# A change to a kernel

A Trainium2 kernel in raw Bass. Each change is traced through the code before it is run; then its result is given, and at the end why.

## The inputs

From the reference program:

~~~python
D_MODEL = 1024
BATCH = 1
SEQ = 512
DEPTH = 1
CHUNK = 64
Q_BLOCK = 128
N_MEM = 256
HEAD_DIM = 64
A_HEADS = 4
A_QK_DIM = HEAD_DIM
A_V_DIM = 2 * HEAD_DIM
B_HEADS = 8
B_DIM = HEAD_DIM
B_LEFT_CHUNKS = 8
B_BAND = B_LEFT_CHUNKS + 1
REL_CLIP = 128
C_HEADS = 4
C_DIM = 128
D_FF = 2816
ROPE_THETA = 10000.0
EPS = 1e-6
NEG = -1e30
N_BRANCH = 3
A_Q = A_HEADS * 2 * A_QK_DIM
A_V = A_HEADS * A_V_DIM
B_W = B_HEADS * B_DIM
C_W = C_HEADS * C_DIM
BRANCH_W = 512
IN_COLS = 2 * A_Q + A_V + 3 * B_W + C_W
_first_inputs = first_inputs
_narrow_inputs = first_inputs
MEM_LEN = 256
NSA_HEADS = 16
NSA_KV_GROUPS = 4
NSA_HPG = NSA_HEADS // NSA_KV_GROUPS
CMP_LEN = 32
CMP_STRIDE = 16
CMP_HIDDEN = 256
SEL_BLOCK = 64
SEL_TOPK = 8
WINDOW = 512
ROPE_THETA_2 = 500000.0
ROPE_DIM = HEAD_DIM // 4
RNN_WIDTH = D_MODEL
RNN_BLOCKS = 16
RNN_BLOCK_DIM = RNN_WIDTH // RNN_BLOCKS
CONV_WIDTH = 4
RGLRU_C = 8.0
XATTN_HEADS = 4
XATTN_WIDTH = XATTN_HEADS * HEAD_DIM
D_FF_2 = 4 * D_MODEL
def setup_inputs(seed=0):
    out = dict(first_inputs(seed))
    for name, value in second_inputs(seed + 1).items():
        if name != "x":
            out[name + "_2"] = value
    return out
def setup_inputs(seed=0):
    import zlib
    import numpy as np
    out = dict(_drawn_inputs(seed))
    spreads = {}
    factors = {'mem_2': 8.0,
     'g_mix_2': 8.0,
     'w_in_2': 8.0,
     'cmp_pos_k_2': 8.0,
     'cmp_pos_v_2': 64.0,
     'w_cmp_k1_2': 8.0,
     'w_cmp_k2_2': 8.0,
     'w_cmp_v1_2': 8.0,
     'w_cmp_v2_2': 8.0,
     'conv_w_2': 64.0,
     'conv_b_2': 64.0,
     'w_rg_a_2': 64.0,
     'b_rg_a_2': 64.0,
     'w_rg_i_2': 64.0,
     'b_rg_i_2': 64.0,
     'rg_lambda_2': 64.0,
     'g_mem_2': 8.0,
     'w_mem_kv_2': 8.0,
     'w_xo_2': 8.0,
     'w_o_2': 8.0,
     'g_mlp_2': 64.0,
     'g_final_2': 8.062,
     'w_up_2': 6.456,
     'w_down_2': 5.896}
    for name, (base, spread) in spreads.items():
        noise = np.random.default_rng([zlib.crc32(name.encode()), seed]).standard_normal(out[name].shape)
        drawn = base * np.exp(spread * noise) if base else spread * noise
        out[name] = __import__('jax').numpy.asarray(drawn.astype(out[name].dtype))
    for name, factor in factors.items():
        out[name] = (out[name] * factor).astype(out[name].dtype)
    return out
~~~

## The kernel

This version passes the check below. Parts that the changes do not touch are left out, as marked.

~~~python
import math
from contextlib import ExitStack
import numpy as np
import concourse.bass as bass
from concourse import mybir
F32 = mybir.dt.float32
F32R = mybir.dt.float32r
ACT = mybir.ActivationFunctionType
ALU = mybir.AluOpType
AX = mybir.AxisListType
P = 128
T = 512
TT = T // P
D = 1024
DC = D // P
MEM = 256
# ... lines 17 to 52 left out
        at, n = CST_COLS[name]
# ... lines 54 to 81 left out
def build(nc, a, out):
    ctx = ExitStack()
    with ctx:
        sem = lambda name: ctx.enter_context(nc.semaphore(name))
# ... lines 86 to 104 left out
        hH = place("hH", [P, DC, T], F32R)
        hL = place("hL", [P, DC, T], F32R)
        wraw = [place(f"wraw{s}", [P, 2048]) for s in range(2)]
        whi = [place(f"whi{s}", [P, 2048], F32R) for s in range(2)]
        wlo = [place(f"wlo{s}", [P, 2048], F32R) for s in range(2)]
        mk_at = top[0]
        mkT = place("mkT", [P, 4, MEM])
# ... lines 112 to 128 left out
        oas = place("oas", [P, 3, 4, TT])
# ... lines 130 to 138 left out
        oa_junk = place("oa_junk", [P, T], at=S_at + 10240)
        def C(name):
# ... lines 141 to 145 left out
        ident = C("ident")
        rb_at = CST_COLS["cosA"][0]
        Rb = cst[:, rb_at:rb_at + T]
# ... lines 149 to 162 left out
        oT = place("oT", [P, 12, T])
# ... lines 164 to 171 left out
        QT = place("QT", [P, 4, T])
        KT = place("KT", [P, 4, T])
# ... lines 174 to 186 left out
        kcv = place("kcv", [P, 4, T])
# ... lines 188 to 212 left out
        kT2 = place("kT2", [P, 4, T])
# ... lines 214 to 217 left out
        ngT = place("ngT", [48, T], at=S_at)
        qx = place("qx", [P, 2, T])
# ... lines 220 to 229 left out
        ps = [ctx.enter_context(nc.psum_tensor(f"ps{b}", [P, T], F32)) for b in range(8)]
# ... lines 231 to 234 left out
        w_lo = [sem(f"w_lo{s}") for s in range(2)]
        slot0_used = sem("slot0_used")
        mm_full = [sem(f"mm_full{b}") for b in range(8)]
        mm_free = [sem(f"mm_free{b}") for b in range(8)]
# ... lines 239 to 245 left out
        turn_full, turn_free = sem("turn_full"), sem("turn_free")
        def rows(w):
            return w.rearrange("(c p) n -> p c n", p=P)
        def cols_of(w, base, step, n=256):
            return lambda i: rows(w)[:, :, bass.ds(i * step + base, n)]
        stages = {}
        count = {"k": 0, "b": [0] * 8, "s0": 0}
        def stage(name, its, src, shp, banks, rel):
            stages[name] = dict(its=its, src=src, shp=shp, k0=count["k"], m0=list(count["b"]), rel=rel,
                                s0=count["s0"], name=name)
            count["k"] += its
            for b in banks:
                count["b"][b] += its
            if rel[0] is None:
                count["s0"] += its
# ... lines 261 to 273 left out
        W2 = a["w_in_2"][0]
# ... lines 275 to 280 left out
        for n in range(3):
            wb = a["w_branch"][0, n]
            stage(f"gate{n}", 4, [cols_of(a["w_gate"][0], 1024 * n, 256), cols_of(wb, 0, 256)],
# ... lines 284 to 286 left out
        quad_stage("kc", 1, W2, 1024)
        quad_stage("gr", 2, W2, 3632)
        quad_stage("xr", 2, W2, 2608)
        quad_stage("m1", 2, W2, 4912 + 1024)
# ... lines 291 to 297 stand in the diff
        quad_stage("wo2", 2, a["w_o_2"][0], 0)
        for half in range(2):
            quad_stage(f"mu{half}", 4, a["w_up_2"][0], 2048 * half)
# ... lines 301 to 318 left out
        G0, at = {}, 0
# ... lines 320 to 322 left out
        PREP, ta, ca = {}, 0, 0
# ... lines 324 to 328 left out
        red0, at = {}, 0
# ... lines 330 to 343 left out
        lam_sum, lam_exp, y_done, y1_done, y2_done, merged = (sem(x) for x in ("lam_sum", "lam_exp", "y_done", "y1_done", "y2_done", "merged"))
# ... lines 345 to 348 left out
        attn_at = {}
# ... lines 350 to 355 left out
        s_full, s_taken, s_masked, s_exp, s_norm = (sem(x) for x in ("s_full", "s_taken", "s_masked", "s_exp", "s_norm"))
        t_full, t_free, pv_done, o_free = (sem(x) for x in ("t_full", "t_free", "pv_done", "o_free"))
        bias_ready, pair_ready = sem("bias_ready"), sem("pair_ready")
        oa_sq, oa_sd, oa_ready = (sem(x) for x in ("oa_sq", "oa_sd", "oa_ready"))
        S_RING, T_RING, PV_RING, O_RING = 4, 2, 3, 2
# ... lines 361 to 366 left out
        def _(sp):
# ... lines 368 to 375 left out
            for S in stages.values():
                def body(i, S=S):
                    for s in range(2):
                        if S["k0"]:
                            sp.wait_ge(w_lo[s], i + S["k0"])
# ... lines 381 to 396 left out
        def _(pool):
# ... lines 398 to 404 left out
            for h in range(8 + 2):
                if h >= 2:
                    b = bias4[(h - 2) % 4]
                    if h < 6:
                        pool.wait_ge(o_free, O_RING + attn_at["B"]["O0"])
                    else:
                        pool.wait_ge(s_masked, attn_at["B"]["S0"] + 8 * ((h - 4) // 2))
                    pool.wait_ge(bias_in[h % 2], 16 * (h // 2))
                    pool.tensor_tensor(b[:, :], bias_raw[:, h % 2, :], C("mask_chunk"), ALU.add).then_inc(bias_ready, 1)
# ... lines 414 to 446 left out
            pool.wait_ge(y1_done, DC)
# ... lines 448 to 451 left out
            pool.wait_ge(pv_done, PV_RING + attn_at["X"]["M0"])
# ... lines 453 to 456 left out
        class Order:
            def __init__(self, eng, sem_):
                self.eng, self.sem, self.n, self.i, self.per = eng, sem_, 0, None, 0
# ... lines 460 to 476 left out
        def full(S, b, i):
            return i + (S["m0"][b] + 1)
        def free_before(S, b, i):
            return i + (S["m0"][b] + 1)
        def free_after(S, b, i):
            return i + (S["m0"][b] + 2)
        def act_split(act, S, s, i):
            if S["name"] == LAST and isinstance(i, int) and i == S["its"] - 1:
                return
            act.wait_ge(w_raw[s], i * 16 + 16 * (S["k0"] + 2))
            if S["rel"][s] is None:
                act.wait_ge(slot0_used, i + (S["s0"] + 1))
            else:
                act.wait_ge(mm_full[S["rel"][s]], full(S, S["rel"][s], i))
            act.activation(whi[s][:, :], wraw[s][:, :], ACT.Copy).then_inc(w_hi[s], 1)
        def dve_split(dve, S, s, i):
            if S["name"] == LAST and isinstance(i, int) and i == S["its"] - 1:
                return
            dve.wait_ge(w_hi[s], i + (S["k0"] + 2))
            dve.tensor_tensor(wlo[s][:, :], wraw[s][:, :], f32(whi[s][:, :]), ALU.subtract).then_inc(w_lo[s], 1)
# ... lines 497 to 507 left out
        def lag_of(kind):
            return 4 if kind in "ANX" else 3
        def width(kind, m, qt):
            if m == "c":
                return 4 * NC32
            return MEM if kind in ("C", "X") else P * (qt + 1)
        def turned(kind, t):
            return kind != "A" or t % 2 == 1
        def turn_no(kind, t):
            return t // 2 if kind == "A" else t
        def last_of_map(kind, t):
            if kind == "A":
                return t // 8 if t % 8 == 7 else None
            if kind == "C":
                return t // 4 if t % 4 == 3 else None
            if kind == "N":
# ... lines 524 to 537 stand in the diff
                self.turned = turned(kind, t)
                self.u = i * A["turns"] + A["T0"] + turn_no(kind, t)
                self.tbank = ps[self.u % 2]
                apart = 2 if kind == "N" else 1
                ends = [x for x in range(t, A["n"], apart) if last_of_map(kind, x) is not None]
                self.map = last_of_map(kind, ends[0])
                self.ends_map = ends[0] == t
                self.M = i * A["maps"] + A["M0"] + self.map
                group = self.map if kind in ("A", "C") else self.map % 2 if kind == "N" else 0
                self.g = group
                self.G = i * A["groups"] + A["O0"] + group
                self.obank = ps[2 + self.G % 2]
                place_ = self.map // 2 if kind == "N" else 0 if kind in ("A", "C") else self.map
                self.starts_group = place_ == 0
                self.ends_group = place_ == {"N": 8, "B": 3, "X": 3}.get(kind, 0)
            def pt(self):
                if not paired(self.kind):
                    return PT[self.M % 2]
                if self.m == "c":
                    return PTc[2 * self.g:2 * self.g + 2]
                ring = PTr if self.kind == "B" else PTr2
                return [ring[:, self.M % 4, h, :] for h in range(2)]
            def pt_free(self):
# ... lines 561 to 571 stand in the diff
                    for q in range(TT):
                        mm = pe.matmul(e.bank[:, q * NC32:(q + 1) * NC32], q_of(e, q), k_of(e, NC32), start=True, stop=True)
# ... lines 574 to 580 stand in the diff
                    for q in range(TT):
                        mm = pe.transpose(e.tbank[0:NC32, q * P:(q + 1) * P], e.Sm[:, q * NC32:(q + 1) * NC32], ident)
                else:
                    for kc in range(e.n // P):
                        mm = pe.transpose(e.tbank[:, kc * P:(kc + 1) * P], e.Sm[:, kc * P:(kc + 1) * P], ident)
                mm.then_inc(t_full, 1)
            def values(e):
                pe.wait_ge(t_free, e.u + T_RING + 1)
                if e.starts_group:
                    pe.wait_ge(o_free, e.G + 1)
                v_of(e, e.pt(), e.obank).then_inc(pv_done, 1)
            for slot in range(0, len(seq) + lag, 2):
                for s in (slot, slot + 1):
                    if s <= last:
# ... lines 595 to 601 stand in the diff
        def act_attention(act, names, o_to):
            seq, lag = steps(names)
            last = len(seq) - 1
            for slot in range(len(seq) + lag - 1):
                if slot <= last:
                    e = seq[slot]
# ... lines 608 to 610 left out
                    else:
# ... lines 612 to 614 left out
                        act.activation(e.Sm[:, 0:e.n], e.Sm[:, 0:e.n], ACT.Exp, bias=st[:, 8 + e.c:9 + e.c],
                                       scale=-1.0, accum_out=st[:, 12 + e.c:13 + e.c]).then_inc(s_exp, 1)
# ... lines 617 to 629 left out
                        dst = dst[:, 0:nk, e.qt * P:(e.qt + 1) * P]
                    act.activation(dst, src, ACT.Copy).then_inc(t_free, 1)
                for te in ((t - 4, t - 3, t - 2, t - 1, t) if t == last else (t - 4,)):
                    if te < 0 or not (seq[te].ends_map and seq[te].ends_group):
# ... lines 634 to 647 stand in the diff
            last = len(seq) - 1
            for slot in range(len(seq) + 1):
                if slot <= last:
                    e = seq[slot]
                    s_, n = e.Sm, e.n
                    dve.wait_ge(s_full, e.s + 1)
                    if e.m == "c":
                        order(dve.tensor_tensor(s_[:, 0:n], e.bank[:, 0:n], C("mask_cmp"), ALU.add))
                        v = s_[:, 0:n].rearrange("p (q k) -> p q k", q=TT)
                        order(dve.tensor_reduce(st[:, 32:36], v, AX.X, ALU.max))
# ... lines 658 to 696 left out
        def attention_over(eng, name):
            A = attn_at[name]
            eng.wait_ge(t_free, T_RING + A["T0"] + A["its"] * A["turns"])
            eng.wait_ge(o_free, O_RING + A["O0"] + A["its"] * A["groups"])
        def mm3(pe, o, lh, ll, rh, rl, start, stop):
            pe.matmul(o, lh, rh, start=start, stop=False)
            pe.matmul(o, lh, rl, start=False, stop=False)
            return pe.matmul(o, ll, rh, start=False, stop=stop)
        def pe_cols(pe, S, banks, rh, rl, ready, n=T, fresh=False, between={}):
            def body(i, chunks_outside=False):
                for s in range(2):
                    nk, nc_ = S["shp"][s]
                    pe.wait_ge(w_lo[s], i + (S["k0"] + 1))
# ... lines 710 to 713 left out
                    if chunks_outside and s == 0:
                        for b in banks[s]:
                            pe.wait_ge(mm_free[b], free_before(S, b, i))
                        for kc in range(nk):
                            ready(pe, s, kc)
                            for g, b in enumerate(banks[s]):
                                mm = product(g, b, kc)
                                if kc == nk - 1:
                                    mm.then_inc(mm_full[b], 1)
# ... lines 723 to 725 left out
                    for g, b in enumerate(banks[s]):
                        pe.wait_ge(mm_free[b], free_before(S, b, i))
# ... lines 728 to 731 left out
                        mm.then_inc(mm_full[b], 1)
# ... lines 733 to 744 left out
        def pe_toks(pe, S, i, lh, ll, ready, tiles=TT, fresh=False, between={}):
            for s in range(2):
                pe.wait_ge(w_lo[s], i + (S["k0"] + 1))
                outside = fresh and s == 0
                for n in range(4 * tiles):
                    k, t = (n // tiles, n % tiles) if outside else (n % 4, n // 4)
                    if s == 0 and k == 0:
                        pe.wait_ge(mm_free[t], free_before(S, t, i))
# ... lines 753 to 758 left out
                    if kc == 7:
                        mm.then_inc(mm_full[t], 1)
# ... lines 761 to 775 left out
        def pe_spread(pe, n, bank):
            pe.wait_ge(diag_ready, n)
            pe.matmul(ps[bank][:, :], ones[:, :], diag[:, :, :].rearrange("p a b -> p (a b)"), start=True, stop=True).then_inc(rr_full, 1)
# ... lines 779 to 786 left out
        def pe_turn(pe, name, cols, nchunks, tiles=TT, src=None):
            t0, c0 = PREP[name]
            if name == "m2":
                pe.wait_ge(mm_free[1], free_after(stages["m2"], 1, 0))
# ... lines 791 to 794 left out
            for c in range(nchunks):
                if c0 + c >= 4:
                    pe.wait_ge(turn_free, c0 + c - 3)
# ... lines 798 to 805 stand in the diff
                if s == 0 or kc >= 4:
                    pe.wait_ge(h_lo, 8 * j + kc + 1)
            return ready
# ... lines 809 to 828 left out
        def pv_a(e, src, ob):
# ... lines 830 to 841 left out
        def pv_b(e, src, ob):
            return pv_pair(ob, e.map, e.map + 1, lambda h, kc: Vt[:, kc, e.i * P + HD * h:e.i * P + HD * h + HD], src)
        def pv_c(e, src, ob):
# ... lines 845 to 848 left out
        def pv_nx(e, src, ob):
# ... lines 850 to 859 left out
        def rows_of(n):
            return slice(HD * n, HD * n + HD)
        def toks(q):
            return slice(q * P, (q + 1) * P)
# ... lines 864 to 893 left out
        def _(pe):
# ... lines 895 to 923 left out
            pe.wait_ge(turn_free, 6)
            pe_norm(pe, "ffn1")
            pe_ffn(pe, 1, "ffn1")
            pe_toks(pe, stages["aq"], 0, hH, hL, hset_ready("mix"), fresh=True,
                    between={("chunk", 2): lambda: pe_sums(pe, "mix")})
            pe_spread(pe, NORM["mix"] + 1, 5)
            pe_toks(pe, stages["ak"], 0, hH, hL, no_wait)
# ... lines 931 to 939 stand in the diff
            pe_toks(pe, stages["bk"], 0, hH, hL, no_wait)
# ... lines 941 to 953 stand in the diff
                    if s == 1:
                        pe_.wait_ge(o_lo, 4 * n + kc + 1)
                pe_cols(pe, stages[f"gate{n}"], QUAD,
                        lambda i, s, kc, n=n: hH[:, kc, :] if s == 0 else oH[n % 2][:, kc, :],
                        lambda i, s, kc, n=n: hL[:, kc, :] if s == 0 else oL[n % 2][:, kc, :], ready)
# ... lines 959 to 970 left out
            pe_cols(pe, stages["m1"], QUAD, hh, hl, no_wait)
            for n in range(2):
                pe_toks(pe, stages["q"], n, hH, hL, no_wait)
                if n:
                    pe_turn(pe, "q0", k2_cols, 4)
            pe_toks(pe, stages["ksv"], 0, hH, hL, no_wait)
            pe_turn(pe, "q1", k2_cols, 4)
# ... lines 978 to 1002 stand in the diff
                return q2[rows_of(e.h // 2), 4 * int(e.name[1]) + 2 * e.i + e.h % 2, toks(q)]
            def k_of(e, n):
                if e.kind == "X":
# ... lines 1006 to 1012 stand in the diff
            for s in range(2):
                pe.wait_ge(w_lo[s], S["k0"] + 1)
                for g in range(4):
                    b = 4 * s + g
                    pe.wait_ge(mm_free[b], free_before(S, b, 0))
                    for kc in range(2):
                        pe.wait_ge(ox_lo, kc + 1)
                        at = kc * 512 + g * P
                        mm = mm3(pe, ps[b][:, :], whi[s][:, at:at + P], wlo[s][:, at:at + P], oxH[:, kc, :], oxL[:, kc, :], kc == 0, kc == 1)
                    mm.then_inc(mm_full[b], 1)
# ... lines 1023 to 1042 left out
        def act_hset(act, name, src_ready, src):
            j = HSET[name]
            for c in range(DC):
                src_ready(c)
                act.activation(hH[:, c, :], src(c), ACT.Copy).then_inc(h_hi, 1)
# ... lines 1048 to 1055 left out
        def act_hi(act, name, c):
            act.activation(hH[:, c, :], xT[:, c, :], ACT.Copy, scale=gain_of(name, c)).then_inc(h_hi, 1)
        def act_sq(act, j, c, i=0):
            act.wait_ge(sq_used, i * 2 + (8 * j + c + 1))
            act.activation(sqb[c % 2][:, :], xT[:, i * 2 + c, :], ACT.Square).then_inc(sq_ready, 1)
        def act_ffn_up(act, n, half):
            S = stages[f"up{n}{half}"]
            g0 = G0[f"{n}{half}"]
            def body(i):
                for g in range(2):
                    if n == 2:
                        act.wait_ge(mm_free[g], free_after(S, g, i))
                        act.activation(act_t[g][:, :], act_t[g][:, :], ACT.Silu).then_inc(silu_done, 1)
                    else:
                        act.wait_ge(mm_full[g], full(S, g, i))
                        act.wait_ge(mm_free[2 + g], free_before(S, 2 + g, i))
                        act.activation(act_t[g][:, :], ps[g][:, :], ACT.Silu).then_inc(mm_free[g], 1)
                act_split(act, S, 0, i)
                for g in range(2):
                    act.wait_ge(mm_free[2 + g], free_after(S, 2 + g, i))
# ... lines 1076 to 1078 left out
        def act_down(act, key, j=None, nxt=None):
            pair = j == NORM["final"]
            S = stages[key]
            def body(i):
                for s in range(2):
                    act_split(act, S, s, i)
                    if j is not None:
                        act.wait_ge(mm_free[2 * s], free_after(S, 2 * s, i))
                        if pair:
                            for m in range(2):
                                act.wait_ge(sq_used, i * 4 + (8 * j + 2 * s + m + 1))
                                gain = {"scale": vec[:, bass.ds(i * 2 + (VEC_COLS["final_norm"][0] + s), 1)]} if m else {}
                                act.activation(sqb[m][:, :], xT[:, i * 2 + s, :], ACT.Square, **gain).then_inc(sq_ready, 1)
# ... lines 1092 to 1100 left out
        def act_quad(act, name, evac, after=None):
            S = stages[name]
            def body(i):
                for b in range(4):
                    act.wait_ge(mm_full[b], full(S, b, i))
                    evac(i, b)
                    if b % 2 == 1:
                        act_split(act, S, b // 2, i)
                if after:
                    after(i)
            loop(act, S["its"], body)
        def act_tok_norm(act, name, tiles, heads, tkb):
# ... lines 1113 to 1118 left out
            for t in range(tiles):
                r = {} if name == "mk" else {"scale": st[:, 4 + t:5 + t]}
                act.wait_ge(mm_full[t], full(S, t, 0))
                if r0 + t >= 2:
                    act.wait_ge(tok_red, r0 + t - 1)
                act.activation(sqb[t % 2][:, :], ps[t][:, :], ACT.Square, **r).then_inc(tok_sq, 1)
# ... lines 1125 to 1133 left out
        def act_turned(act, name, n, dst, scale=1.0, w=T):
            _, c0 = PREP[name]
            for c in range(n):
                act.wait_ge(turn_full, c0 + c + 1)
                act.activation(dst(c), ps[4 + (c0 + c) % 4][:, 0:w], ACT.Copy, scale=scale).then_inc(turn_free, 1)
        def act_plain_toks(act, name, i, dst, tiles=TT, src=lambda t: ps[t][:, :], r_at=None):
            S = stages[name]
            for t in range(tiles):
                r = {} if r_at is None else {"scale": st[:, r_at + t:r_at + t + 1]}
                act.wait_ge(mm_full[t], full(S, t, i))
# ... lines 1144 to 1146 left out
        def _(act):
# ... lines 1148 to 1158 left out
            for s in range(2):
                act.wait_ge(w_raw[s], 16)
                act.activation(whi[s][:, :], wraw[s][:, :], ACT.Copy).then_inc(w_hi[s], 1)
# ... lines 1162 to 1174 left out
            for t in range(MT):
                act.wait_ge(mm_full[t], full(S, t, 0))
# ... lines 1177 to 1187 left out
            for n, name in enumerate(("aq", "ak")):
                act_split(act, stages[name], 0, 0)
                if n:
                    act_turned(act, "aq", 4, lambda c: QT[:, c, :])
                act_tok_norm(act, name, TT, 8, tk)
            act_split(act, stages["av"], 0, 0)
# ... lines 1194 to 1199 stand in the diff
                act_split(act, stages[name], 0, 0)
                if n:
                    act_turned(act, "bq", 4, lambda c: QT[:, c, :], gs[:, 1:2])
                act_tok_norm(act, name, TT, 8, tk)
                if n == 0:
                    act_turned(act, "oa", 4, lambda c: oT[:, c, :], gs[:, 0:1])
            act_split(act, stages["bv"], 0, 0)
            act_plain_toks(act, "bv", 0, lambda t: Vt[:, t, :], r_at=4)
            act_turned(act, "bk", 4, lambda c: KT[:, c, :], V("b_k"))
            act_attention(act, ["B"], lambda e: oT[:, e.i + 4, :])
# ... lines 1210 to 1213 left out
            def split_o(n):
                if n == 2:
                    act.wait_ge(mm_full[3], full(stages["gate0"], 3, 3))
                for c in range(4):
                    act.activation(oH[n % 2][:, c, :], oT[:, 4 * n + c, :], ACT.Copy).then_inc(o_hi, 1)
            act.wait_ge(o_free, O_RING + attn_at["C"]["O0"] + 4)
            act.wait_ge(turn_free, PREP["cq"][1] + 4)
            split_o(0)
            split_o(1)
            for n in range(3):
                S = stages[f"gate{n}"]
                def body(i, S=S, n=n):
                    for g in range(2):
                        act.wait_ge(mm_free[g], free_after(S, g, i))
# ... lines 1228 to 1238 left out
            def resid_evac(name, j, nxt):
                S = stages[name]
                def evac(i, b):
                    act.wait_ge(mm_free[b], free_after(S, b, i))
                    act.wait_ge(sq_used, 8 * j + 4 * i + b + 1)
                    act.activation(sqb[b % 2][:, :], xT[:, 4 * i + b, :], ACT.Square).then_inc(sq_ready, 1)
# ... lines 1245 to 1255 left out
            def g_evac(i, b):
                act.wait_ge(mm_free[b], free_after(stages["gr"], b, i))
# ... lines 1258 to 1284 left out
                act.activation(rg[:, c, :], rg[:, c, :], ACT.Tanh, scale=sp8[:, 7, c:c + 1]).then_inc(rg_t, 1)
            def gate_evac(name):
                def evac(i, b):
                    n = 4 * i + b
# ... lines 1289 to 1301 stand in the diff
                               src=lambda t: ps[t][:, :].rearrange("p (g j d) -> p g j d", g=2, j=4), r_at=76)
            for n, name in enumerate(("ksv", "kwv")):
                S = stages[name]
                act_split(act, S, 0, 0)
                if n == 0:
                    act_turned(act, "q1", 4, lambda c: q2[:, 4 + c, :], 0.125)
                for t in range(TT):
                    act.wait_ge(mm_full[t], full(S, t, 0))
                    r = st[:, 76 + t:77 + t]
                    act.activation(tk2[:, t, 256 * n:256 * n + 256], ps[t][:, 0:256], ACT.Copy, scale=r)
                    act.activation(v2[:, t, 256 * n:256 * n + 256], ps[t][:, 256:512], ACT.Copy, scale=r).then_inc(mm_free[t], 1)
# ... lines 1313 to 1325 stand in the diff
            act_quad(act, "m0", gate_evac("m0"))
            S = stages["xo"]
            for s in range(2):
                for g in range(4):
                    b = 4 * s + g
                    act.wait_ge(mm_full[b], full(S, b, 0))
                    act.activation(yx[:, b, :], ps[b][:, :], ACT.Copy).then_inc(mm_free[b], 1)
                act_split(act, S, s, 0)
            last_gate = gate_evac("m2g")
# ... lines 1335 to 1347 left out
            for half in range(2):
                S = stages[f"mu{half}"]
                def body(i, S=S, half=half):
                    g0 = 16 * half
                    k0 = G0[f"m{half}"]
                    for b in range(4):
                        act.wait_ge(mm_free[b], free_after(S, b, i))
                        act.activation(gH[:, i * 4 + b, :], act_t[b % 2][:, :], ACT.Square).then_inc(g_hi, 1)
                        act.wait_ge(g_lo, i * 4 + (k0 + b - 1))
                        act.activation(prod[b % 2][:, :], act_t[b % 2][:, :], ACT.Square).then_inc(g_prod, 1)
# ... lines 1358 to 1384 left out
        def dve_lo(dve, j, c, src):
            dve.wait_ge(h_hi, 8 * j + c + 1)
            dve.tensor_tensor(hL[:, c, :], src, f32(hH[:, c, :]), ALU.subtract).then_inc(h_lo, 1)
# ... lines 1388 to 1400 left out
        def dve_ffn_up(dve, n, half):
            S = stages[f"up{n}{half}"]
            g0 = G0[f"{n}{half}"]
            def body(i):
                if n == 2:
                    for g in range(2):
                        dve.wait_ge(mm_full[g], full(S, g, i))
                        dve.wait_ge(mm_free[2 + g], free_before(S, 2 + g, i))
                        dve.tensor_tensor(act_t[g][:, :], ps[g][:, :], Rb, ALU.mult).then_inc(mm_free[g], 1)
                dve_split(dve, S, 0, i)
                for g in range(2):
                    dve.wait_ge(mm_full[2 + g], full(S, 2 + g, i))
                    if n == 2:
                        dve.wait_ge(silu_done, i * 2 + (g0 - G0["20"] + g + 1))
                    else:
                        dve.wait_ge(mm_free[g], free_after(S, g, i))
# ... lines 1417 to 1422 left out
        def dve_down(dve, order, key, scale, nxt=None, factor=False):
            S = stages[key]
            def body(i):
                for s in range(2):
                    dve.wait_ge(mm_full[2 * s], full(S, 2 * s, i))
# ... lines 1428 to 1498 left out
        def _(dve):
# ... lines 1500 to 1524 left out
            for s in range(2):
                dve.wait_ge(w_hi[s], 1)
                dve.tensor_tensor(wlo[s][:, :], wraw[s][:, :], f32(whi[s][:, :]), ALU.subtract).then_inc(w_lo[s], 1)
# ... lines 1528 to 1562 left out
            def after_turns(name, v=None):
                dve.wait_ge(turn_free, PREP[name][1] + 4)
                if v:
                    dve.wait_ge(mm_free[3], free_after(stages[v], 3, 0))
# ... lines 1567 to 1570 left out
            dve.wait_ge(o_free, O_RING + attn_at["B"]["O0"])
            for h in range(4):
                v = oT[:, h, :].rearrange("p (q d) -> p q d", q=TT)
                dve.tensor_tensor(v, v, oas[:, 2, h, :].unsqueeze(2).broadcast_to([P, TT, P]), ALU.mult).then_inc(oa_ready, 1)
# ... lines 1575 to 1585 left out
            def split_o(n):
                for c in range(4):
                    dve.wait_ge(o_hi, 4 * n + c + 1)
                    dve.tensor_tensor(oL[n % 2][:, c, :], oT[:, 4 * n + c, :], f32(oH[n % 2][:, c, :]), ALU.subtract).then_inc(o_lo, 1)
            split_o(0)
            split_o(1)
            for n in range(3):
                S = stages[f"gate{n}"]
                def body(i, S=S, n=n):
                    for g in range(2):
                        dve.wait_ge(mm_full[g], full(S, g, i))
                        dve.wait_ge(mm_free[2 + g], free_before(S, 2 + g, i))
                        dve.tensor_tensor(sg[g][:, :], ps[g][:, :], Rb, ALU.mult).then_inc(mm_free[g], 1)
                    dve_split(dve, S, 0, i)
                    for g in range(2):
                        dve.wait_ge(mm_full[2 + g], full(S, 2 + g, i))
# ... lines 1602 to 1605 left out
                        if n:
                            dve.wait_ge(mm_free[2 + g], free_after(S, 2 + g, i))
# ... lines 1608 to 1619 left out
            def resid(name, nxt):
                S = stages[name]
                def work(i, b):
                    dve.wait_ge(mm_full[b], full(S, b, i))
# ... lines 1624 to 1644 left out
            for m, at in enumerate((76, 4)):
                if m:
                    dve.wait_ge(rr_full, j + 1)
                dve.tensor_tensor(diag[:, :, :], ident.unsqueeze(1).broadcast_to([P, TT, P]),
# ... lines 1649 to 1661 stand in the diff
                for k in range(16):
                    if m and not k:
                        dve.wait_ge(cmp_h, 2)
                    dve.tensor_scalar(RB[:, k, :, :], Z[m][:, :, 2 * k:2 * k + 16 * (NCMP - 1) + 1:16],
                                      V("pos_k" if m == 0 else "pos_v", k), None, ALU.add).then_inc(cmp_rb, 1)
            dve.wait_ge(spilled, 16)
            def g_scale(i, b):
                dve.wait_ge(mm_full[b], full(stages["gr"], b, i))
                dve.tensor_tensor(gg[:, 4 * i + b, :], ps[b][:, :], Rb, ALU.mult).then_inc(mm_free[b], 1)
# ... lines 1671 to 1691 left out
            def conv(i, b):
                c = 4 * i + b
                dve.wait_ge(mm_full[b], full(stages["xr"], b, i))
                dve.tensor_tensor(xp[c % 2][:, 3:T + 3], ps[b][:, :], Rb, ALU.mult).then_inc(mm_free[b], 1)
                dve.wait_ge(mm_free[b], free_after(stages["xr"], b, i))
# ... lines 1697 to 1726 left out
            def scaled_gate(name, used, merge):
                def work(i, b):
                    c = 4 * i + b
                    dve.wait_ge(mm_full[b], full(stages[name], b, i))
                    if c >= 2:
                        dve.wait_ge(merged, used + c - 1)
                    dve.tensor_tensor(sgm[c % 2][:, :], ps[b][:, :], Rb, ALU.mult).then_inc(mm_free[b], 1)
                    if c:
                        dve.wait_ge(merge_done, used + c)
                        merge(c - 1)
                dve_quad(dve, name, work)
                dve.wait_ge(merge_done, used + DC)
# ... lines 1739 to 1750 stand in the diff
            for s in range(2):
                dve_split(dve, stages["ksv"], s, 0)
# ... lines 1753 to 1773 stand in the diff
            def merge(used, src, last):
                def work(c):
                    dve.tensor_tensor(src[:, c, :], src[:, c, :], sgm[c % 2][:, :], ALU.mult).then_inc(merged, 1)
                    dve.wait_ge(merged, used + c + 1)
# ... lines 1778 to 1797 left out
            for half in range(2):
                S = stages[f"mu{half}"]
                def body(i, S=S, half=half):
                    g0 = 16 * half
                    k0 = G0[f"m{half}"]
# ... lines 1803 to 1805 left out
                    for b in range(4):
                        dve.wait_ge(mm_full[b], full(S, b, i))
                        dve.wait_ge(g_prod, i * 4 + (g0 + b + 1))
                        dve.scalar_tensor_tensor(act_t[b % 2][:, :], ps[b][:, :], 0.0, Rb, ALU.max, ALU.mult).then_inc(mm_free[b], 1)
# ... lines 1810 to 1829 left out
        at, n = VEC_COLS[name]
# ... lines 1831 to 1848 left out
    at = np.clip(np.arange(P)[:, None] + T - P - np.arange(T)[None, :], -P, P) + P
# ... lines 1850 to 1863 left out
~~~

## The check

Each version is built for the chip and then run in the instruction-level simulator with its race detector on. The run must end, and the outputs must be finite and agree with the reference within bounds. A version can fail by a data race, a semaphore race, a deadlock, NaN or inf, wrong values, a read of memory that it has not written, or a refusal by the build. The simulator fills memory that was never written with NaN and refuses most reads of bytes that still belong to an earlier tile.

## Change 1, to the kernel above

~~~diff
--- before.py
+++ after.py
@@ -291,7 +291,7 @@
         tok_stage("q", 2, W2, 0)
         tok_stage("ksv", 1, W2, 1536)
         tok_stage("kwv", 1, W2, 2048)
-        stage("qx", 1, [cols_of(W2, 4656, 0), cols_of(W2, 2560, 0, 48)], [(8, 256), (8, 48)], range(4), [1, 2])
+        stage("qx", 1, [cols_of(W2, 2560, 0, 48), cols_of(W2, 4656, 0)], [(8, 48), (8, 256)], range(4), [2, 1])
         quad_stage("m0", 2, W2, 4912)
         stage("xo", 1, [cols_of(a["w_xo_2"][0], 0, 0, 512), cols_of(a["w_xo_2"][0], 512, 0, 512)], [(2, 512)] * 2, range(8), [3, 7])
         quad_stage("m2g", 2, W2, 4912 + 2048)
@@ -524,14 +524,14 @@
                 return t // 4 * 2 + t % 2 if t % 4 >= 2 else None
             return t // 2 if t % 2 == 1 else None
         class Step:
-            def __init__(self, name, i, t, k):
+            def __init__(self, name, i, t, k, bank0):
                 A = attn_at[name]
                 self.name, self.kind, self.i, self.k = name, name[0], i, k
                 kind = self.kind
                 self.h, self.m, self.qt = step_of(kind, t)
                 self.first = t == 0
                 self.s = i * A["n"] + A["S0"] + t
-                self.bank, self.c = ps[4 + self.s % 4], self.s % 4
+                self.bank, self.c = ps[4 + (bank0 + k) % 4], self.s % 4
                 ring = Sm[0:4] + Sm[5:6] if kind == "B" else Sm[0:lag_of(kind) + 2]
                 self.Sm = ring[k % len(ring)]
                 self.n = width(kind, self.m, self.qt)
@@ -561,11 +561,13 @@
                 return self.M + PV_RING - (3 if paired(self.kind) else 1)
         def steps(names):
             at = [(n, i, t) for n in names for i in range(attn_at[n]["its"]) for t in range(attn_at[n]["n"])]
-            return [Step(n, i, t, k) for k, (n, i, t) in enumerate(at)], lag_of(names[0])
-        def pe_attention(pe, names, q_of, k_of, v_of):
+            bank0 = PREP[{"A": "ak", "B": "bk", "C": "cq", "N0": "kk"}[names[0]]][1]
+            return [Step(n, i, t, k, bank0) for k, (n, i, t) in enumerate(at)], lag_of(names[0])
+        def pe_attention(pe, names, q_of, k_of, v_of, turn, chunk_of):
             seq, lag = steps(names)
             last = len(seq) - 1
             def score(e):
+                pe.wait_ge(turn_free, PREP[turn][1] + max(chunk_of(e), min(e.k, 3)) + 1)
                 if e.s >= S_RING:
                     pe.wait_ge(s_masked, e.s + 1 - S_RING)
                 if e.m == "c":
@@ -574,7 +576,7 @@
                 else:
                     mm = pe.matmul(e.bank[:, 0:e.n], q_of(e, e.qt), k_of(e, e.n), start=True, stop=True)
                 mm.then_inc(s_full, 1)
-            def turn(e):
+            def turned_over(e):
                 pe.wait_ge(s_norm, e.s + 1)
                 pe.wait_ge(t_free, e.u + 1)
                 if e.m == "c":
@@ -595,7 +597,7 @@
                         score(seq[s])
                 for t in (slot - lag, slot + 1 - lag):
                     if 0 <= t <= last and seq[t].turned:
-                        turn(seq[t])
+                        turned_over(seq[t])
                     for te in ((t - 2, t - 1, t) if t == last else (t - 2,) if t < last else ()):
                         if te >= 0 and seq[te].ends_map:
                             values(seq[te])
@@ -634,14 +636,6 @@
                         continue
                     e = seq[te]
                     act.wait_ge(pv_done, e.M + PV_RING + 1)
-                    if e.kind == "A":
-                        head = 2 * e.i + e.g
-                        if head:
-                            act.wait_ge(oa_sq, head)
-                        for q in range(TT):
-                            sq = act.activation(oa_junk[:, q * P:(q + 1) * P], e.obank[:, q * P:(q + 1) * P], ACT.Square,
-                                                accum_out=oas[:, 0, head, q:q + 1])
-                        sq.then_inc(oa_sq, 1)
                     act.activation(o_to(e), e.obank[:, :], ACT.Copy).then_inc(o_free, 1)
         def dve_attention(dve, order, names, mask_of, gate_of=None):
             seq, lag = steps(names)
@@ -798,8 +792,6 @@
                 for t in range(tiles):
                     mm = pe.transpose(ps[4 + (c0 + c) % 4][:, t * P:(t + 1) * P], cols(t, c), ident)
                 mm.then_inc(turn_full, 1)
-        def turns_over(name):
-            nc.tensor.wait_ge(turn_free, PREP[name][1] + 4)
         def hset_ready(name):
             j = HSET[name]
             def ready(pe, s, kc):
@@ -931,9 +923,8 @@
             pe_turn(pe, "aq", tk_cols, 4)
             pe_toks(pe, stages["av"], 0, hH, hL, no_wait)
             pe_turn(pe, "ak", tk_cols, 4)
-            turns_over("ak")
             pe_attention(pe, ["A"], lambda e, q: QT[rows_of(e.m), e.i * 2 + e.h, toks(q)],
-                         lambda e, n: KT[rows_of(e.m), e.i * 2 + e.h, 0:n], pv_a)
+                         lambda e, n: KT[rows_of(e.m), e.i * 2 + e.h, 0:n], pv_a, "ak", lambda e: 2 * e.i + e.h)
             attention_over(pe, "A")
             pe_toks(pe, stages["bq"], 0, hH, hL, no_wait)
             pe_turn(pe, "oa", lambda t, c: oT[:, c, t * P:(t + 1) * P], 4)
@@ -941,13 +932,13 @@
             pe_turn(pe, "bq", tk_cols, 4)
             pe_toks(pe, stages["bv"], 0, hH, hL, no_wait)
             pe_turn(pe, "bk", tk_cols, 4)
-            turns_over("bk")
-            pe_attention(pe, ["B"], lambda e, q: QT[rows_of(e.h), e.i, toks(q)], lambda e, n: KT[rows_of(e.h), e.i, 0:n], pv_b)
+            pe_attention(pe, ["B"], lambda e, q: QT[rows_of(e.h), e.i, toks(q)], lambda e, n: KT[rows_of(e.h), e.i, 0:n], pv_b,
+                         "bk", lambda e: e.i)
             attention_over(pe, "B")
             pe_toks(pe, stages["cq"], 0, hH, hL, no_wait)
             pe_turn(pe, "cq", tk_cols, 4)
-            turns_over("cq")
-            pe_attention(pe, ["C"], lambda e, q: QT[:, e.i * 2 + e.h, toks(q)], lambda e, n: mkT[:, e.i * 2 + e.h, 0:n], pv_c)
+            pe_attention(pe, ["C"], lambda e, q: QT[:, e.i * 2 + e.h, toks(q)], lambda e, n: mkT[:, e.i * 2 + e.h, 0:n], pv_c,
+                         "cq", lambda e: 2 * e.i + e.h)
             attention_over(pe, "C")
             for n in range(3):
                 def ready(pe_, s, kc, n=n):
@@ -978,25 +969,25 @@
             pe_toks(pe, stages["kwv"], 0, hH, hL, no_wait)
             S = stages["qx"]
             pe.wait_ge(w_lo[0], S["k0"] + 1)
+            pe.wait_ge(mm_free[2], free_before(S, 2, 0))
+            for kc in range(DC):
+                mm = mm3(pe, ps[2][0:48, :], whi[0][:, kc * 48:(kc + 1) * 48], wlo[0][:, kc * 48:(kc + 1) * 48],
+                         hH[:, kc, :], hL[:, kc, :], kc == 0, kc == 7)
+            mm.then_inc(mm_full[2], 1)
+            pe.wait_ge(w_lo[1], S["k0"] + 1)
             for g in range(2):
                 pe.wait_ge(mm_free[g], free_before(S, g, 0))
                 for kc in range(DC):
                     at = kc * 256 + g * P
-                    mm = mm3(pe, ps[g][:, :], whi[0][:, at:at + P], wlo[0][:, at:at + P], hH[:, kc, :], hL[:, kc, :], kc == 0, kc == 7)
+                    mm = mm3(pe, ps[g][:, :], whi[1][:, at:at + P], wlo[1][:, at:at + P], hH[:, kc, :], hL[:, kc, :], kc == 0, kc == 7)
                 mm.then_inc(mm_full[g], 1)
-            pe.wait_ge(w_lo[1], S["k0"] + 1)
-            pe.wait_ge(mm_free[2], free_before(S, 2, 0))
-            for kc in range(DC):
-                mm = mm3(pe, ps[2][0:48, :], whi[1][:, kc * 48:(kc + 1) * 48], wlo[1][:, kc * 48:(kc + 1) * 48],
-                         hH[:, kc, :], hL[:, kc, :], kc == 0, kc == 7)
-            mm.then_inc(mm_full[2], 1)
+                if g == 0:
+                    pe.wait_ge(mm_free[2], free_after(S, 2, 0))
+                    pe.wait_ge(mm_free[3], free_before(S, 3, 0))
+                    for t in range(TT):
+                        mm = pe.transpose(ps[3][:, t * 48:(t + 1) * 48], ngT[:, t * P:(t + 1) * P], ident[0:48, 0:48])
+                    mm.then_inc(mm_full[3], 1)
             pe_turn(pe, "kk", k2_cols, 4)
-            pe.wait_ge(mm_free[2], free_after(S, 2, 0))
-            pe.wait_ge(mm_free[3], free_before(S, 3, 0))
-            for t in range(TT):
-                mm = pe.transpose(ps[3][:, t * 48:(t + 1) * 48], ngT[:, t * P:(t + 1) * P], ident[0:48, 0:48])
-            mm.then_inc(mm_full[3], 1)
-            turns_over("kk")
             def q_of(e, q):
                 if e.kind == "X":
                     return qx[rows_of(e.h), e.i, toks(q)]
@@ -1006,7 +997,8 @@
                     return m2kT[rows_of(e.h), e.i, 0:n]
                 aa = int(e.name[1])
                 return kcT[rows_of(e.h // 2), aa, :] if e.m == "c" else kT2[rows_of(e.h // 2), (2 if e.m == "w" else 0) + aa, 0:n]
-            pe_attention(pe, ["N0", "N1", "X"], q_of, k_of, pv_nx)
+            pe_attention(pe, ["N0", "N1", "X"], q_of, k_of, pv_nx, "kk",
+                         lambda e: 3 if e.kind == "X" else {"c": 0, "s": 0, "w": 2}[e.m] + int(e.name[1]))
             attention_over(pe, "X")
             pe_cols(pe, stages["m0"], QUAD, hh, hl, no_wait)
             S = stages["xo"]
@@ -1194,6 +1186,14 @@
             act_plain_toks(act, "av", 0, lambda t: Vt[:, t, :], r_at=4)
             act_turned(act, "ak", 4, lambda c: KT[:, c, :])
             act_attention(act, ["A"], lambda e: oT[:, 2 * e.i + e.g, :])
+            act.wait_ge(o_free, O_RING + attn_at["A"]["O0"] + 4)
+            for head in range(4):
+                if head:
+                    act.wait_ge(oa_sq, head)
+                for q in range(TT):
+                    sq = act.activation(oa_junk[:, q * P:(q + 1) * P], oT[:, head, q * P:(q + 1) * P], ACT.Square,
+                                        accum_out=oas[:, 0, head, q:q + 1])
+                sq.then_inc(oa_sq, 1)
             act.wait_ge(oa_sq, 4)
             act.activation(oas[:, 1, :, :], oas[:, 0, :, :], ACT.Sqrt, bias=eps[:, 0:1], scale=1.0 / P).then_inc(oa_sd, 1)
             for n, name in enumerate(("bq", "bk")):
@@ -1289,13 +1289,14 @@
                     act.wait_ge(mm_free[b], free_after(stages[name], b, i))
                     act.activation(sgm[n % 2][:, :], sgm[n % 2][:, :], ACT.Sigmoid).then_inc(merge_done, 1)
                 return evac
-            act_quad(act, "m1", gate_evac("m1"))
             for c in range(DC):
                 act.wait_ge(rg_m2, c + 1)
                 act.activation(rg[:, c, :], rg[:, c, :], ACT.Sqrt).then_inc(rg_mult, 1)
-            act.wait_ge(y1_done, DC)
+            act_quad(act, "m1", gate_evac("m1"))
             for n in range(2):
                 act_split(act, stages["q"], 0, n)
+                if n == 0:
+                    act.wait_ge(y1_done, DC)
                 if n:
                     act_turned(act, "q0", 4, lambda c: q2[:, c, :], 0.125)
                 act_plain_toks(act, "q", n, lambda t: tk2[:, t, :].rearrange("p (j g d) -> p g j d", g=2, j=4),
@@ -1313,13 +1314,13 @@
                 act_split(act, S, 1, 0)
             S = stages["qx"]
             act_split(act, S, 0, 0)
-            act_turned(act, "kk", 4, lambda c: kT2[:, c, :])
             act.wait_ge(mm_full[3], full(S, 3, 0))
             act.activation(ng[:, :, :], ps[3][:, 0:192].rearrange("p (q n) -> p q n", q=TT), ACT.Sigmoid).then_inc(mm_free[3], 1)
-            act_split(act, S, 1, 0)
+            act_turned(act, "kk", 4, lambda c: kT2[:, c, :])
             act.wait_ge(qz_zero, 4)
             act_attention(act, ["N0", "N1", "X"],
                           lambda e: ox[:, e.i, :] if e.kind == "X" else yn[:, 4 * int(e.name[1]) + 2 * e.g + e.i, :])
+            act_split(act, S, 1, 0)
             act.wait_ge(o_free, O_RING + attn_at["X"]["O0"] + 2)
             for c in range(2):
                 act.activation(oxH[:, c, :], ox[:, c, :], ACT.Copy).then_inc(ox_hi, 1)
@@ -1649,13 +1650,13 @@
                                   st[:, at:at + 4].unsqueeze(2).broadcast_to([P, TT, P]), ALU.mult).then_inc(diag_ready, 1)
             dve_spread(dve, order, j + 1)
             def k_evac(i, b):
-                dve.wait_ge(mm_full[b], full(stages["kc"], b, i))
-                dve.tensor_tensor(kcv[:, b, :], ps[b][:, :], Rb, ALU.mult).then_inc(mm_free[b], 1)
-                if b == 1:
+                if b == 2:
                     dve.wait_ge(rr_full, j + 2)
                     for c in range(DC):
                         dve.scalar_tensor_tensor(xT[:, c, :], xT[:, c, :], V("final_norm", c), ps[6][:, :],
                                                  ALU.mult, ALU.mult).then_inc(h_tmp, 1)
+                dve.wait_ge(mm_full[b], full(stages["kc"], b, i))
+                dve.tensor_tensor(kcv[:, b, :], ps[b][:, :], Rb, ALU.mult).then_inc(mm_free[b], 1)
             dve_quad(dve, "kc", k_evac)
             def blocks(m):
                 dve.wait_ge(z_in[m], 16 * 8)
@@ -1739,12 +1740,11 @@
                 merge(DC - 1)
             def merge1(c):
                 dve.tensor_tensor(gg[:, c, :], gg[:, c, :], sgm[c % 2][:, :], ALU.mult).then_inc(merged, 1)
-            scaled_gate("m1", 0, merge1)
-            for c in range(DC):
                 dve.wait_ge(rg_mult, c + 1)
                 order(dve.tensor_tensor(gi[:, c, :], gi[:, c, :], rg[:, c, :], ALU.mult))
                 order(dve.tensor_tensor_scan(rg[:, c, :], av[:, c, :], gi[:, c, :], 0.0, ALU.mult, ALU.add))
                 dve.tensor_tensor(yacc[:, c, :], gg[:, c, :], rg[:, c, :], ALU.mult).then_inc(y1_done, 1)
+            scaled_gate("m1", 0, merge1)
             for n in range(2):
                 dve_split(dve, stages["q"], 0, n)
                 dve_tok_rope(dve, order, f"q{n}", "q", n)
@@ -1753,21 +1753,21 @@
             dve_split(dve, stages["kwv"], 0, 0)
             dve_tok_rope(dve, order, "kk", "kwv", 0)
             S = stages["qx"]
+            dve.wait_ge(mm_full[2], full(S, 2, 0))
+            dve.tensor_tensor(ngT[:, :], ps[2][0:48, :], Rb[0:48, :], ALU.mult).then_inc(mm_free[2], 1)
+            dve_split(dve, S, 0, 0)
             for g in range(2):
                 dve.wait_ge(mm_full[g], full(S, g, 0))
                 dve.scalar_tensor_tensor(qx[:, g, :], ps[g][:, :], 0.125, Rb, ALU.mult, ALU.mult).then_inc(mm_free[g], 1)
-            dve_split(dve, S, 0, 0)
-            dve.wait_ge(mm_full[2], full(S, 2, 0))
-            dve.tensor_tensor(ngT[:, :], ps[2][0:48, :], Rb[0:48, :], ALU.mult).then_inc(mm_free[2], 1)
-            dve.wait_ge(mm_free[3], free_after(stages["qx"], 3, 0))
+            dve.wait_ge(mm_free[3], free_after(S, 3, 0))
             order(dve.tensor_tensor(ng[:, :, 0:48:3], ng[:, :, 0:48:3], C("valid").unsqueeze(2).broadcast_to([P, TT, 16]), ALU.mult))
-            dve_split(dve, stages["qx"], 1, 0)
             dve.wait_ge(turn_free, PREP["kk"][1] + 4)
             def gate_of(e):
                 col = 3 * ((2 * int(e.name[1]) + e.h // 2) * 4 + 2 * e.i + e.h % 2) + "csw".index(e.m)
                 return ng[:, :, col] if e.qt is None or e.m == "c" else ng[:, e.qt, col:col + 1]
             dve_attention(dve, order, ["N0", "N1", "X"],
                           lambda e, n: C("mask_chunk")[:, 0:n] if e.kind == "X" else C("mask_causal")[:, T - n:T], gate_of)
+            dve_split(dve, S, 1, 0)
             for c in range(2):
                 dve.wait_ge(ox_hi, c + 1)
                 dve.tensor_tensor(oxL[:, c, :], ox[:, c, :], f32(oxH[:, c, :]), ALU.subtract).then_inc(ox_lo, 1)
~~~

### Trace

1. Hunks in order.
 - `qx` stage: slot 0 gets the 48-column source, slot 1 the 256-column one; `rel` becomes `[2, 1]`.
 - `Step`: score bank is `ps[4 + (bank0 + k) % 4]`, with `bank0` from `PREP`.
 - `pe_attention`: each score waits on `turn_free`; `turns_over` goes; inner `turn` is renamed.
 - `act_attention`: head squares of "A" leave the loop.
 - PE calls for A, B, C and N/X get a turn name and a chunk function.
 - PE `qx`: bank 2 first, `ng` transposes into `ps[3]` between g=0 and g=1.
 - ACT: squares read `oT` after attention A; `rg` Sqrt before `m1`; `y1_done` wait after the first `q` split; sigmoid before the kk turns; slot-1 split after attention.
 - DVE: `k_evac`, `merge1` and `qx` are reordered.

2. Stage swap. Shapes are (8, 48) = 384 and (8, 256) = 2048 elements, both within a 2048-element slot. `act_split(S,0)` waits on `mm_full[2]`, the last reader of slot 0. `act_split(S,1)` waits on `mm_full[1]`, and g=1 is the last reader of slot 1. PE indexes `kc*48` in `whi[0]` and `kc*256+g*P` in `whi[1]`. Counts per bank stay one each.

3. Score banks. Do scores overwrite a turned chunk that ACT still reads? Chunk c sits in bank 4+(c0+c)%4 and score k in 4+(c0+k)%4. Score 0 waits for c0+1 or more, score 1 for c0+2, score 3 for c0+4; each covers its bank's chunk. Score 4 reuses score 0's bank: c0+4 is required, and `s_masked >= e.s-3` covers score 0. A middle trip, k=9, reuses the bank of k=5, and `s_masked >= e.s-3` covers it. The last trips are the same, since s and k advance together. For k<4 the older attention's scores are covered by `s_masked`.

4. Operands of early scores. A reads `KT` chunk 2i+h, B reads chunk i, C reads `QT` chunk 2i+h, and each is the chunk waited for. For "s" N reads `kT2` chunk aa, for "w" 2+aa; the lambda gives the same. `QT` for A and B comes from an earlier ACT turn, so a higher count on `turn_free` covers it. X asks for chunk 3, and `qx` is written by DVE before its attention work, which `s_masked` reflects. ACT's turned copies need only `turn_full`, already issued by PE, so no cycle arises.

5. PE/ACT/DVE order in `qx`. PE multiplies bank 2. DVE waits `mm_full[2]`, writes `ngT`, raises `mm_free[2]`, then needs `w_hi[0]`, which ACT gives after `mm_full[2]`. PE does g=0, waits `mm_free[2]`, transposes and raises `mm_full[3]`, then does g=1. ACT takes `mm_full[3]` and writes `ng`. DVE evacuates g=0 and g=1, then waits on bank 3's release. PE then turns kk. Nothing waits on a later item. Transposes into `tbank` wait on `s_norm`, and values wait on `t_free`, which ACT raises after the sigmoid has read `ps[3]`.

6. Late slot-1 split. ACT runs it after attention and DVE too. PE needs `w_lo[1]` only in `m0`, after `attention_over`. This closes.

7. `m1` reorder. ACT's Sqrt pass needs `rg_m2`, produced by DVE ahead of `m1`, so it does not wait on `m1`. DVE `merge1(0)` runs at c=1 after `merge_done`, then needs `rg_mult >= 1`. The last, `merge1(7)`, needs 8. `gg` is read for `yacc` after `merged` was raised by the same queue; does that read see finished data? `order` on the two operations before it waits on their completion. The Trainium skill's Vector page says the pipeline flush is no visibility fence for a same-engine read after write, except that one intervening DVE operation removes it. In-queue `gg` write, `gi`, scan and then `yacc` leave two ordered operations between. The `y1_done` wait still precedes the first `tk2` write.

8. `k_evac`. The former action after bank 1 and the new action before bank 2 fall at the same point relative to evacuations; only a split between them can move ahead. No fault.

9. Squares of A. The added block waits `o_free >= O_RING + O0 + 4`; A has 2 trips of 2 groups, so 4 increments is right and the reads of `oT` are ordered. Each head writes four slices of `oa_junk`, and `oa_sq` orders head against head, 1 to 3.

10. Who else may use `oa_junk`, at `S_at + 10240`, once A is over? Formerly each Square preceded the same head's `o_free` increment. Any agent waiting for A's last `o_free` was therefore ordered after all junk writes. Pool does exactly that: for h<6, `pool.wait_ge(o_free, O_RING + attn_at["B"]["O0"])`, then `pool.tensor_tensor(b[:, :], ...)` into `bias4[0..3]`. After the change all 16 Squares come after that same count, so Pool and ACT are both released by it.

11. Does `bias4` cover that address? Its placement is left out. Printed signs: Pool waits for A to be finished before writing, so `bias4` shares space with A's working buffers. B's ring is `Sm[0:4] + Sm[5:6]`, dropping `Sm[4]`, whereas A uses `Sm[0:6]`. With 2048-byte tiles from `S_at`, `Sm[4]` would be at +8192. The scratch at +10240 is next to it, and `Sm[5]` must lie elsewhere, because A wrote both in the passing code. Four bias tiles from +8192 would run to +16384 and make `bias4[1]` the junk tile.

12. Would another wait order them? Pool's remaining wait is `bias_in`, which counts DMA loads, not ACT work; no printed Pool wait names `oa_sq` or `oa_sd`. The later guards on `s_masked` apply only from h=6. With the layout of step 11, `bias4[1]` at h=3 is unordered with the Squares, and data could suffer too if junk lands after the bias.

13. Forecast. The score-bank mapping and `qx` reorder close with definite waits. The one lost order is between ACT's scratch writes and whatever reuses the area after A's last `o_free`, with Pool's bias writes the likely partner. The layout is not printed, so this is probable rather than certain; a data race is the expected first failure.

Verdict before the run: it fails with a data race (chance of passing: 42 in 100).

### Result

The version passed the check. It also gave the right result on a Trainium2 chip.

## Why change 1 passed

A near version failed with a data race:

~~~text
PsumBankConflict: PSUM bank conflict (core 0): PE WRITE(ps4) and the earlier Activation READ(ps4) both use PSUM bank 4, partitions 0-31, and nothing orders them: the earlier instruction is Activation instruction #206 and engine PE is only synchronized with Activation instructions through #204.
Prior Instruction I-9304 : ACT Activation wait:S[turn_full]>=13 out=[dt.float32@KT_114_set+1024:[[2048, 128], [1, 512]]] in=[dt.float32@ps4_set:[[512, 128], [1, 512]], 0, 1, 0] func=ActivationFunctionType.Copy  update:S[turn_free]++1
[cut]
~~~

From that version to this one:

~~~diff
--- before.py
+++ after.py
@@ -525,5 +525,5 @@
             return t // 2 if t % 2 == 1 else None
         class Step:
-            def __init__(self, name, i, t, k):
+            def __init__(self, name, i, t, k, bank0):
                 A = attn_at[name]
                 self.name, self.kind, self.i, self.k = name, name[0], i, k
@@ -532,5 +532,5 @@
                 self.first = t == 0
                 self.s = i * A["n"] + A["S0"] + t
-                self.bank, self.c = ps[4 + self.s % 4], self.s % 4
+                self.bank, self.c = ps[4 + (bank0 + k) % 4], self.s % 4
                 ring = Sm[0:4] + Sm[5:6] if kind == "B" else Sm[0:lag_of(kind) + 2]
                 self.Sm = ring[k % len(ring)]
@@ -562,10 +562,11 @@
         def steps(names):
             at = [(n, i, t) for n in names for i in range(attn_at[n]["its"]) for t in range(attn_at[n]["n"])]
-            return [Step(n, i, t, k) for k, (n, i, t) in enumerate(at)], lag_of(names[0])
+            bank0 = PREP[{"A": "ak", "B": "bk", "C": "cq", "N0": "kk"}[names[0]]][1]
+            return [Step(n, i, t, k, bank0) for k, (n, i, t) in enumerate(at)], lag_of(names[0])
         def pe_attention(pe, names, q_of, k_of, v_of, turn, chunk_of):
             seq, lag = steps(names)
             last = len(seq) - 1
             def score(e):
-                pe.wait_ge(turn_free, PREP[turn][1] + chunk_of(e) + 1)
+                pe.wait_ge(turn_free, PREP[turn][1] + max(chunk_of(e), min(e.k, 3)) + 1)
                 if e.s >= S_RING:
                     pe.wait_ge(s_masked, e.s + 1 - S_RING)
~~~

The near version broke at the hand-over of PSUM banks from the turned chunks to the first scores. ACT reads chunk c from `ps[4 + (c0 + c) % 4]`.

The near version put scores in `ps[4 + self.s % 4]` and waited only for `PREP[turn][1] + chunk_of(e) + 1`. Its message shows the gap. The ACT read waits for `turn_full` >= 13, so c0 + c = 12. Its output offset of 1024 elements in `KT` is chunk 2, so c0 = 10 and the bank is `ps4`. The pair is likely score 0 of A, which went to `ps4` after waiting only for `turn_free` >= 11, chunk 0. That fits PE being synchronised through ACT #204 while the read is #206.

Here `4 + (bank0 + k) % 4` puts score 0 in `ps6`, the bank of chunk 0. Score 2 takes `ps4` and waits, through `max(chunk_of(e), min(e.k, 3))`, for at least 10 + 2 + 1 = 13, which is chunk 2's release. From k = 4 on, the same attention's earlier score is covered by `s_masked`.

The rule comes from the message and the Trainium skill's PSUM page: two engines on one bank and quadrant need an order. The chip's right result was reported separately from the simulator's pass.

The trace in hindsight. Steps 10 to 12 went wrong. Step 10 correctly saw that the Squares into `oa_junk` moved behind A's last `o_free`. Step 11 then asked whether `bias4` covers `S_at + 10240` and answered from "Printed signs", assuming 2048-byte tiles from `S_at` and four bias tiles from +8192. No printed line places `bias4` there. `Sm[0:4] + Sm[5:6]` shows only that B avoids `Sm[4]`, and the wait on `o_free` fixes a time, not an address. Step 11's own remark that `Sm[5]` "must lie elsewhere" already showed that the tiles need not run on from `S_at`. For these SBUF tiles an unordered pair without an overlap is no race; the pass with the race detector on found none.

Step 3 holds, also for k < 4. That wait covers scores through s - 4. The printed turns from "ak" on advance c0 in fours, and A, B and C each issue a multiple of four scores, so the older score in the same bank is s - 4. `attention_over` orders the older scores as well, since it waits for all turns and all outputs.

To carry over. When a blanket wait is replaced by per-chunk waits, check for each early write both the operand chunk it reads and the chunk that last used its bank. For two engines in SBUF, call a lost order a race only if placements show the bytes overlap; in PSUM one bank and quadrant is enough.
